# A change to a kernel

A Trainium2 kernel in raw Bass for eight cores. Each change is traced through the code before it is run; then its result is given, and at the end why.

## The inputs

From the reference program:

~~~python
D_MODEL = 1024
BATCH = 8
SEQ = 4096
DEPTH = 2
N_MIXERS = 2
D_FF = 2816
D_PLE = 256
CONV_WIDTH = 3
RET_HEADS = 4
RET_QK_DIM = D_MODEL // RET_HEADS
RET_V_DIM = 2 * RET_QK_DIM
RET_CHUNK = 128
ROPE_BASE = 10000.0
NORM_EPS = 1e-6
N_CONV_LAYERS = (DEPTH + N_MIXERS - 1) // N_MIXERS
N_RET_LAYERS = DEPTH // N_MIXERS
N_NORMS = 8
FFN1_PRE, FFN1_POST, MIX_PRE, MIX_POST, FFN2_PRE, FFN2_POST, PLE_PRE, PLE_POST = range(N_NORMS)
kernel_name = "hybrid_shortconv_retention_macaron"
def setup_inputs(seed: int = 0) -> dict:
    key = jax.random.key(seed)
    ks = jax.random.split(key, 16)
    f32 = jnp.float32
    def w(k, shape, fan_in):
        return jax.random.normal(k, shape, f32) * (fan_in ** -0.5)
    ret_in_width = 2 * RET_HEADS * RET_QK_DIM + 2 * RET_HEADS * RET_V_DIM
    return {
        "x": jax.random.normal(ks[0], (BATCH, SEQ, D_MODEL), f32),
        "p": jax.random.normal(ks[1], (DEPTH, BATCH, SEQ, D_PLE), f32),
        "norm_g": 1.0 + 0.05 * jax.random.normal(ks[2], (DEPTH, N_NORMS, D_MODEL), f32),
        "ffn1_w_gate": w(ks[3], (DEPTH, D_MODEL, D_FF), D_MODEL),
        "ffn1_w_up": w(ks[4], (DEPTH, D_MODEL, D_FF), D_MODEL),
        "ffn1_w_down": w(ks[5], (DEPTH, D_FF, D_MODEL), D_FF),
        "ffn2_w_gate": w(ks[6], (DEPTH, D_MODEL, D_FF), D_MODEL),
        "ffn2_w_up": w(ks[7], (DEPTH, D_MODEL, D_FF), D_MODEL),
        "ffn2_w_down": w(ks[8], (DEPTH, D_FF, D_MODEL), D_FF),
        "conv_w_in": w(ks[9], (N_CONV_LAYERS, D_MODEL, 3 * D_MODEL), D_MODEL),
        "conv_w": w(ks[10], (N_CONV_LAYERS, CONV_WIDTH, D_MODEL), CONV_WIDTH),
        "conv_w_out": w(ks[11], (N_CONV_LAYERS, D_MODEL, D_MODEL), D_MODEL),
        "ret_w_in": w(ks[12], (N_RET_LAYERS, D_MODEL, ret_in_width), D_MODEL),
        "ret_w_out": w(ks[13], (N_RET_LAYERS, RET_HEADS * RET_V_DIM, D_MODEL), RET_HEADS * RET_V_DIM),
        "ple_w_proj": w(ks[14], (DEPTH, D_PLE, D_MODEL), D_PLE),
        "ple_w_gate": w(ks[15], (DEPTH, D_MODEL, D_MODEL), D_MODEL),
    }
~~~

## The kernel

This version passes the check below. Parts that the changes do not touch are left out, as marked.

~~~python
import numpy as np
import concourse.bass as bass
import concourse.mybir as mybir
from concourse.bass_utils import run_bass_kernel_spmd
F32 = mybir.dt.float32
BF16 = mybir.dt.bfloat16
AF = mybir.ActivationFunctionType
ALU = mybir.AluOpType
P = 128
D = 1024
KC = D // P
DFF = 2816
FC = DFF // P
DPLE = 256
TT = 512
NB = TT // P
# ... lines 17 to 21 left out
N_CORES = 8
SEQ = 4096
NT = SEQ // TT
NBLK = SEQ // P
# ... lines 26 to 28 left out
SUBS = [("ffn", 0, 1, FFN1_POST, (0, MIX_PRE)), ("conv", 0, 0, MIX_POST, (0, FFN2_PRE)),
        ("ffn", 0, 2, FFN2_POST, (0, PLE_PRE)), ("ple", 0, 0, PLE_POST, (1, FFN1_PRE)),
        ("ffn", 1, 1, FFN1_POST, (1, MIX_PRE)), ("ret", 1, 0, MIX_POST, (1, FFN2_PRE)),
# ... lines 32 to 41 stand in the diff
    return [("pg", l, k) for k in range(KC)] + [("pp", l, k) for k in range(2)]
# ... lines 43 to 53 left out
SETF = FC // 2
SET = 7
STAGE = 2
SCRA = 7
# ... lines 58 to 64 stand in the diff
    plan = []
    def w(stage, units):
        assert len(units) % 2 == 0
        plan.extend(("w", tuple(units[i:i + 2]), stage) for i in range(0, len(units), 2))
# ... lines 69 to 78 stand in the diff
    def ple(l, stage):
        room(("px", l, 0), stage, 8)
# ... lines 81 to 104 left out
        self.unit = {}
# ... lines 106 to 138 left out
def hid_buffer(p):
    return p % 3 if p < NPAIR - 2 else 0 if p == NPAIR - 2 else 2
def hid_before(p):
    return max(n for n in range(p) if hid_buffer(n) == hid_buffer(p))
def schedule(ring):
    steps = []
    stage = [0]
    pace = [0, 0]
# ... lines 147 to 150 left out
    def stage_to(n):
        while staged[0] < min(n, len(names)):
            add("ls", staged[0])
            staged[0] += 1
    def stage_next():
        n = staged[0]
        if n < len(names) and n < staged[1] + STAGE and n > 0 and names[n][1] == names[n - 1][1]:
            stage_to(n + 1)
    normed = [0] * (LAST + 2)
    def add(*s):
        steps.append(s)
        if s[0] == "tail":
            normed[s[1] + 1] += 1
    def pump(most, held=None, ahead=False):
        while ring.next < len(ring.entries) and most > 0:
            ent = ring.entries[ring.next]
            if ent["stage"] > stage[0] + (1 if ahead else 0):
                return
            if any(o["left"] for o in ent["before"]):
                return
            if ent["name"][0] == "px" and ent["name"][2] < NT - 3 and normed[sub_of("ple", ent["name"][1], 0)] < NB * (ent["name"][2] + 1):
                return
            most -= 1
            ent["on"] = True
            ring.next += 1
            if ent["kind"] == "w":
                add("w", ent["id"], held or holder[0])
            elif ent["kind"] == "q":
                stage_to(ent["src"] + 1)
                add("q", ent["id"])
                staged[1] += 1
            elif ent["name"][0] == "p":
                add("p", *ent["name"][1:])
            elif ent["name"][0] == "px" and ent["name"][2] < NT - 3:
                add("px", ent["name"][1], ent["name"][2])
            elif ent["name"][0] == "hid":
                add("hl", ent["name"][1], ent["name"][2])
    def need_unit(u):
        ent = ring.unit[u][0] if u in ring.unit else ring.set[u] if u in ring.set else ring.room[u]
        while not ent["on"]:
            n = ring.next
            pump(1, None, True)
            assert ring.next > n, u
    def done(u):
        ent = ring.unit[u][0] if u in ring.unit else ring.set[u] if u in ring.set else ring.room[u]
        ent["left"] -= 1
# ... lines 197 to 199 left out
        pace[0] = 0 if t == 0 else 1 if t == NT - 1 else 3
    def tick(loads=True):
        stage_next()
        if not loads:
            pace[1] -= 1
        else:
            pump(2 if pace[0] else 1)
        pace[1] += 1
        if loads and pace[0] and pace[1] % pace[0] == 0:
            pump(2 if pace[0] == 1 else 1, None, True)
        for q in pend:
            q[0] -= 1
        due = [q for q in pend if q[0] <= 0]
        pend[:] = [q for q in pend if q[0] > 0]
        for q in due:
            add(*q[1])
# ... lines 216 to 228 stand in the diff
            for f in range(SETF):
                need_unit(("g", i, a, f))
# ... lines 231 to 241 stand in the diff
                    if f == 1:
# ... lines 243 to 249 stand in the diff
                    pump(1, None, True)
                elif k == 0 or f % 2 == 0:
                    pump(1)
            if s == NQ - 1:
# ... lines 254 to 306 stand in the diff
            need_unit(("hid", i, j))
        add("hl", i, 2)
        for part in range(3):
# ... lines 310 to 491 left out
        stage[0] = 9
# ... lines 493 to 525 left out
    add("xl", "pre", 0, 0)
# ... lines 527 to 541 stand in the diff
        stage[0] = STAGE_OF[i]
        pace[0] = 0
        after = SUBS[i + 1][0] if not last else None
# ... lines 545 to 559 left out
def xn_buffer(i, tag):
    kind = SUBS[i][0]
    if kind == "ffn":
        return (tag + SHIFT[i]) % 4
    if tag == 0 and kind != "ple":
        return 4
    if kind == "conv":
        return tag % 2
# ... lines 568 to 581 stand in the diff
        self.parts, self.quad = {}, {}
        self.hidden, self.hload = {}, {}
        self.rg, self.ro = Tally(), Tally()
        self.xb, self.xl_before, self.xout = {}, {}, {}
        self.xn = {}
        self.pair, self.freed = {}, []
        xbs, xouts, xns = [], [0] * 4, [0] * 5
        hids, hls = [0] * 4, [0] * 3
        def take(key, *frees):
            n = len(self.freed)
            self.pair[key] = n
            self.freed.append(frees)
        def store(i, bi):
            s = self.xb["res", i, bi][0]
            xouts[s] += 16
# ... lines 597 to 617 stand in the diff
                if s[3] == 0:
                    self.ts.mark(s[1:3])
            elif k == "q":
                name = ring.entries[s[1]]["name"]
                before = list(self.parts.values())[-1] if self.parts else (0, 0, 0)
# ... lines 623 to 631 stand in the diff
            elif k == "dq":
                self.dq.mark(s[1:])
# ... lines 634 to 691 left out
            elif k == "ro":
                take(s, ("xsum", len(self.post) + 1))
                self.ro.mark(s[1:])
# ... lines 695 to 709 stand in the diff
            return ("cow", self.cow[1, u[1]]) if u[1] < KC - 1 else ("co", self.co[1, NT - 1, NB - 1])
# ... lines 711 to 723 left out
    def set_left(self, name):
        if name[0] == "g":
            return [("gm", 7 * self.gq[name[1], name[2], NQ - 1, name[3]])]
        _, i, j = name
        return [("dqw", self.dqw[i, j])] if j < SETF - 1 else [("dm", 7 * self.dq[i, NPAIR - 1])]
# ... lines 729 to 737 stand in the diff
        return self.set_left(o["name"]) if o["kind"] == "q" else self.room_left(o["name"])
# ... lines 739 to 750 left out
def sub_of(kind, l, w):
    return next(i for i, s in enumerate(SUBS) if s[0] == kind and s[1] == l and s[2] == w)
def build(T=SEQ):
# ... lines 754 to 757 left out
    C = Counts(steps, ring)
    ENT = ring.entries
    SETS = list(ring.set)
    def din(name, shape):
        return nc.dram_tensor(name, list(shape), F32, kind="ExternalInput").ap()
# ... lines 763 to 775 left out
    xn_d = nc.dram_tensor("xn", [T, D], BF16, kind="Internal").ap()
    hid_d = nc.dram_tensor("hid", [NT, 2, P, FC, 2 * P], BF16, kind="Internal").ap()
# ... lines 778 to 782 left out
    def sbuf(name, shape, dt):
        return enter(nc.sbuf_tensor(name, [P] + list(shape), dt))
    xb = sbuf("xb", [4, D], F32)
    xo = sbuf("xo", [2, D], BF16)
    gr = sbuf("gr", [3, D], F32)
    junky = sbuf("junky", [D], BF16)
    junkx = sbuf("junkx", [D], BF16)
    stat = sbuf("stat", [32], F32)
    negh = sbuf("negh", [1], F32)
    ident = sbuf("ident", [P], BF16)
# ... lines 793 to 797 left out
    gtmp = sbuf("gtmp", [6, TT], F32)
# ... lines 799 to 801 left out
    psum = enter(nc.psum_tensor("ps", [P, 8, 512], F32))
    psum16 = psum.bitcast(BF16)
    def view(ap, shape):
        if len(shape) == 2:
            return ap.rearrange("p (a b) -> p a b", a=shape[0])
        if len(shape) == 3:
            return ap.rearrange("p (a b c) -> p a b c", a=shape[0], b=shape[1])
        return ap
# ... lines 810 to 819 left out
    def room_b16(name, off, *shape):
        n = int(np.prod(shape))
        at = ring.room[name]["slot"] * CELL + off // 2
        return view(wring[:, at:at + n], shape)
    def unit(u):
# ... lines 825 to 841 stand in the diff
        return {1: tbuf[2], 2: x0[:, 0:4], 3: x1[:, 0:4], 4: tbuf[0], 5: x1[:, 4:8],
# ... lines 843 to 852 left out
    stage = [view(stg[:, j], (2, 2, TT)) for j in range(STAGE)]
# ... lines 854 to 874 left out
    on = [gtmp[:, 2 + 2 * j:4 + 2 * j].rearrange("p a b -> p (a b)").bitcast(BF16).rearrange("p (n e) -> p n e", n=NB) for j in range(2)]
# ... lines 876 to 885 left out
    BS, BO, BP, BD = 0, 1, 3, 6
# ... lines 887 to 892 left out
    def pair_of(key):
        return 2 * (C.pair[key] % 4)
    def both(b):
# ... lines 896 to 908 stand in the diff
    s_w = [enter(nc.semaphore("s_w%d" % j)) for j in range(NLOAD)]
    s_stg = [enter(nc.semaphore("s_stg%d" % j)) for j in range(STAGE)]
    s_hst = [enter(nc.semaphore("s_hst%d" % j)) for j in range(4)]
    s_hld = [enter(nc.semaphore("s_hld%d" % j)) for j in range(3)]
    s_xin = [enter(nc.semaphore("s_xin%d" % j)) for j in range(4)]
    s_xout = [enter(nc.semaphore("s_xout%d" % j)) for j in range(4)]
    s_xno = [enter(nc.semaphore("s_xno%d" % j)) for j in range(2)]
    s_xni = [enter(nc.semaphore("s_xni%d" % j)) for j in range(5)]
# ... lines 917 to 919 left out
    s_ktm = [enter(nc.semaphore("s_ktm%d" % j)) for j in range(2)]
# ... lines 921 to 936 stand in the diff
        for o in ent["before"]:
            for name, n in C.left(o):
                eng.wait_ge(S[name], n)
    def tables_free(eng, j):
        for bi in range(NBLK - 4 + 2 * j, NBLK - 2 + 2 * j):
# ... lines 942 to 948 left out
    def tensor(pe):
        def landed(u):
            ent = ring.unit[u][0]
            pe.wait_ge(s_w[ent["sem"]], ent["landed"])
# ... lines 953 to 977 stand in the diff
            k = NQ * a + s
            b0, b1 = pair_of(("gq", *key, 0)), pair_of(("gq", *key, 1))
            x = moving(i, k)
            w = weight_set("g", *key[:2], f)
            ts = 5 * (C.ts[i, k] - 1)
# ... lines 983 to 989 stand in the diff
            products = ((5, W5, b0 + 1, True, 0), (4, W4, b1, True, 3), (1, W1, b0, True, 4), (6, W6, b1 + 1, True, 1),
                        (3, W3, b0 + 1, False, 2), (2, W2, b1, False, 0), (7, W7, b0, False, 5))
            for n, (operand, wk, bank, begin, summed_at) in enumerate(products):
# ... lines 993 to 998 left out
                for c in range(4):
                    ins = pe.matmul(psum[:, bank], w[:, wk, c * P:(c + 1) * P], x[operand][:, c], start=begin and c == 0, stop=c == 3,
                                    skip_group_check=True)
                ins.then_inc(S["gm"], 1)
        def down(i, p):
            q = C.dq[i, p]
            b0, b1 = pair_of(("dq", i, p, 0)), pair_of(("dq", i, p, 1))
# ... lines 1006 to 1101 left out
        pj = [0]
# ... lines 1103 to 1201 left out
        def gates(t, c):
# ... lines 1203 to 1210 left out
            wt = unit(("rg", c))
            for k in range(KC):
                ins = pe.matmul(psum[:, bb + c % 2], wt[:, k * P:(k + 1) * P], xn[0][:, k], start=k == 0, stop=k == KC - 1)
            ins.then_inc(S["rg"], 1)
        def ret_out(i, t, n):
            b = pair_of(("ro", i, t, n))
            banks_free(("ro", i, t, n))
            for c in range(4 * H):
# ... lines 1219 to 1222 left out
                wt = unit(("ro", c))
                for hf in range(2):
                    ins = pe.matmul(psum[:, b + hf], yr[c // 8][:, c % 8, n * P:(n + 1) * P], wt[:, hf * 512:(hf + 1) * 512],
                                    start=c == 0, stop=c == 4 * H - 1)
                if c == 4 * H - 1:
                    ins.then_inc(S["ro"], 1)
                elif t == NT - 1 and n == NB - 1:
# ... lines 1230 to 1251 stand in the diff
                down(*s[1:])
            elif k == "ci":
# ... lines 1254 to 1271 left out
    def scalar(act):
        def pre_squares(r, slot):
            if r > 1:
                act.wait_ge(S["xsq"], r - 1)
            act.activation(junkx[:], xb[:, slot], AF.Square, scale=1.0 / 32.0,
                           accum_out=stat[:, 12 + r % 4:13 + r % 4]).then_inc(S["xsq"], 1)
        def down_squares(i, bi):
            q = C.post[i, bi]
            act.wait_ge(S["fix"], 4 * C.dq[i, bi // 2] - (0 if bi % 2 else 2))
            if q > 1:
                act.wait_ge(S["ysq"], q - 1)
            else:
                act.wait_ge(S["warm"], 1)
            act.activation(junky[:], both(pair_of(("dq", i, bi // 2, bi % 2))), AF.Square, scale=2.0 / 32.0,
# ... lines 1286 to 1293 stand in the diff
                act.wait_ge(S["oso%d" % (hd % 2)], 16 * (hd // 2))
            act.wait_ge(S["or"], c + 1)
            act.activation(on[hd % 2][:, n], psum[:, BO + n % 2], AF.Copy,
                           scale=stat[:, 28 + c % 2:29 + c % 2]).then_inc(S["on"], 1)
# ... lines 1298 to 1303 left out
        def half(c, j):
# ... lines 1305 to 1308 left out
            else:
                g = 2 * n + j
                u = 8 * NT * H + g
                act.wait_ge(S["pj"], u + 1)
                act.wait_ge(S["k0"], 2 * NT * H)
# ... lines 1314 to 1328 stand in the diff
            if k == "first":
                n = s[1]
# ... lines 1331 to 1361 stand in the diff
                if q > 2:
                    act.wait_ge(S["hq"], 2 * (q - 2))
                act.wait_ge(S["gm"], 7 * (q - 1) + 1)
                act.activation(m5[q % 2], psum[:, b0 + 1], AF.Copy).then_inc(S["gc"], 1)
                act.wait_ge(S["gm"], 7 * (q - 1) + 2)
                act.activation(m4[q % 2], psum[:, b1], AF.Copy).then_inc(S["gc"], 1)
# ... lines 1368 to 1371 left out
                before = s[1:]
# ... lines 1373 to 1376 left out
            elif k == "q":
# ... lines 1378 to 1382 left out
                for at, src in ((W4, w[:, 1, 1]), (W3, w[:, 0, 0])) if name[0] == "g" else ((W5, w[:, 1, 1]), (W2, w[:, 0, 0])):
# ... lines 1384 to 1393 stand in the diff
                q = C.dq[i, p]
# ... lines 1395 to 1404 stand in the diff
                        act.wait_ge(S["fix"], 4 * (q - 2))
                    act.wait_ge(S["dm"], 7 * (q - 1) + 1)
                    act.activation(m5[p % 2], psum[:, b0 + 1], AF.Copy).then_inc(S["dmc"], 1)
                elif part == 1:
                    act.wait_ge(S["dm"], 7 * (q - 1) + 2)
                    act.activation(m4[p % 2], psum[:, b1], AF.Copy).then_inc(S["dmc"], 1)
# ... lines 1411 to 1486 left out
            elif k == "rg":
# ... lines 1488 to 1494 left out
                act.activation(sgb[n % 4], psum[:, pair_of(("rg", t, c - c % 2)) + c % 2], AF.Silu).then_inc(S["gs"], 1)
    def vector(dve):
# ... lines 1497 to 1504 stand in the diff
            dve.scalar_tensor_tensor(out=xo[:, (r - 1) % 2], in0=xb[:, slot], scalar=stat[:, 20 + r % 4:21 + r % 4],
                                     in1=gr[:, gs], op0=ALU.mult, op1=ALU.mult).then_inc(S["xo"], 1)
        def post(i, bi, y):
            q = C.post[i, bi]
            slot, landed = C.xb["res", i, bi]
            gs, gn = gain_slot(1 + 2 * i)
# ... lines 1511 to 1516 left out
            dve.tensor_tensor(out=xb[:, slot], in0=y, in1=xb[:, slot], op=ALU.add).then_inc(S["xsum"], 1)
        def turn_first(hd, g, j):
# ... lines 1519 to 1522 left out
            cs = cst[t % 2]
# ... lines 1524 to 1553 left out
        def gated_early(g):
# ... lines 1555 to 1557 left out
            dve.tensor_tensor(out=yr[0][:, g], in0=sga[g % 3], in1=ot[:, g], op=ALU.mult).then_inc(S["gy"], 1)
        rot2 = [None]
        dve.memset(negh[:], -0.5).then_inc(S["init"], 1)
# ... lines 1561 to 1581 stand in the diff
                tags = [xn_buffer(i, 2 * n), xn_buffer(i, 2 * n + 1)]
# ... lines 1583 to 1592 stand in the diff
                        b, c = C.xout[o[1], o[2]]
                        dve.wait_ge(s_xout[b], c)
                    else:
                        dve.wait_ge(S["gm"], 7 * C.gq[i, (n - 2) // NQ, (n - 2) % NQ, SETF - 1])
# ... lines 1597 to 1610 left out
            elif k == "gq":
                i, a, t, f = s[1:]
                q = C.gq[s[1:]]
                b0, b1 = pair_of((*s, 0)), pair_of((*s, 1))
                r5, r1 = m5[q % 2], m1[q % 2]
                gm, gf, gl = 7 * (q - 1), 4 * (q - 1), 2 * (q - 1)
# ... lines 1617 to 1621 left out
                dve.tensor_tensor(out=r1, in0=r1, in1=psum[:, b1], op=ALU.subtract).then_inc(S["gf"], 1)
                dve.wait_ge(S["gf"], gf + 2)
                dve.tensor_tensor(out=r1, in0=psum[:, b1 + 1], in1=r1, op=ALU.add).then_inc(S["gf"], 1)
                dve.wait_ge(S["gm"], gm + 7)
# ... lines 1626 to 1632 stand in the diff
                elif first < 4:
                    for bi in (NBLK - 2, NBLK - 1):
                        j, c = xn_stored(i, bi)
                        dve.wait_ge(s_xno[j], c)
                else:
# ... lines 1638 to 1647 stand in the diff
                name = ent["name"]
# ... lines 1649 to 1658 left out
            elif k == "sum":
                i, p, part = s[1:]
# ... lines 1661 to 1715 left out
                dve.tensor_copy(out=u[:, 0:2], in_=halo[:, m]).then_inc(S["ch0"], 1)
                dve.wait_ge(S["ci2"], c)
                dve.wait_ge(S["cc"], c)
                dve.tensor_tensor(out=u[:, 2:TT + 2], in0=tmp, in1=psum[:, b + 1], op=ALU.mult).then_inc(S["cu"], 1)
                dve.wait_ge(S["cu"], c)
                dve.tensor_copy(out=halo[:, m], in_=u[:, TT:TT + 2]).then_inc(S["ch"], 1)
# ... lines 1722 to 1729 left out
                dve.tensor_tensor(out=bvt[:, m], in0=tmp, in1=psum[:, bb], op=ALU.mult).then_inc(S["bv"], 1)
# ... lines 1731 to 1799 left out
    def gpsimd(pool):
# ... lines 1801 to 1807 left out
        def post(i, bi):
            q = C.post[i, bi]
            eps = 4.0 * EPS if SUBS[i][0] == "ffn" else EPS
            rsqrt(q % 4, 4 + q % 4, 8 + q % 4, eps, "ysq", q, None, "ya", "yr")
        def pre(i, bi):
# ... lines 1813 to 1824 stand in the diff
                    pool.wait_ge(S[name], n)
# ... lines 1826 to 1910 left out
    def sync(sp):
# ... lines 1912 to 1917 stand in the diff
                    sp.wait_ge(S["yn"], C.post[(o - 1) // 2, NBLK - 1])
                else:
                    sp.wait_ge(S["xo"], max(C.pre[o // 2, b] for b in range(NBLK)))
            sp.dma_start(out=gr[:, gs], in_=ng_d[l, n]).then_inc(s_gr[gs], 16)
        def load_x(kind, i, bi):
            slot, _ = C.xb[kind, i, bi]
            o = C.xl_before[kind, i, bi]
            if o is not None:
                if o[0] == "pre":
                    sp.wait_ge(S["xo"], C.pre[0, o[2]])
                else:
                    os_, on_ = C.xout[o[1], o[2]]
# ... lines 1930 to 1936 stand in the diff
                sp.wait_ge(s_xout[fs], fn)
# ... lines 1938 to 1940 left out
            sp.dma_start(out=xb[:, slot], in_=blk(x_d if i == 0 else xs_d, bi)).then_inc(s_xin[slot], 16)
# ... lines 1942 to 1948 left out
        def load_xn(i, tag):
            kind = SUBS[i][0]
            b, _ = C.xn[i, tag]
            t = tag
# ... lines 1953 to 1963 stand in the diff
                    elif tag < 3:
                        sp.wait_ge(S["ci0"], C.ci[i - 1, NT - 3 + tag, KC - 1])
                    else:
                        sp.wait_ge(S["co"], C.co[i - 1, NT - 1, NB - 1])
# ... lines 1968 to 2009 left out
        def load_hidden(i, p):
# ... lines 2011 to 2019 stand in the diff
            hidden_stored(sp, i, p // 2)
            sp.dma_start(out=hid[i, hid_buffer(p)], in_=hid_d[p // 2, p % 2]).then_inc(s_hld[hid_buffer(p)], 16)
        def store_x(i, bi):
            slot, _ = C.xb["res", i, bi]
            sp.wait_ge(S["xsum"], C.post[i, bi])
            sp.dma_start(out=blk(y_d if i == LAST else xs_d, bi), in_=xb[:, slot]).then_inc(s_xout[slot], 16)
        def store_xn(i, bi):
            s, n = xn_stored(i, bi)
            sp.wait_ge(S["xo"], C.pre[i, bi])
            sp.dma_start(out=blk(xn_d, bi), in_=xo[:, s]).then_inc(s_xno[s], 16)
# ... lines 2030 to 2034 left out
        def turn_k(hd):
# ... lines 2036 to 2038 left out
            if hd >= 2:
                sp.wait_ge(S["bd"], 4 * hd - 4)
# ... lines 2041 to 2043 left out
        for s in steps:
# ... lines 2045 to 2052 stand in the diff
                load_xn(*s[1:])
            elif k == "px":
# ... lines 2055 to 2057 left out
            elif k == "small":
                sp.dma_start(out=cw[:], in_=cw_d).then_inc(S["small"], 16)
# ... lines 2060 to 2067 stand in the diff
                    store_xn(s[1] + 1, s[2])
            elif k == "pe":
# ... lines 2070 to 2105 left out
        for slot in range(4):
# ... lines 2107 to 2113 left out
    for cm in reversed(cms):
        cm.__exit__(None, None, None)
    return nc
def make_consts(T):
# ... lines 2118 to 2132 left out
    cs = np.stack([np.cos(ang), np.sin(ang), -np.sin(ang)], axis=1).astype(f32)
    return {"c_ident": np.eye(P, dtype=f32), "c_mask": mask.reshape(P, H * P), "c_dk": dk, "c_eq": eq, "c_cs": cs}
def pack_weights(w):
    out = []
    def cols(m, c0, n):
# ... lines 2138 to 2146 stand in the diff
            return w["conv_w_out"][0][u[1] * P:(u[1] + 1) * P]
# ... lines 2148 to 2168 left out
    def cols(m, c0, n):
        return m[:, c0:c0 + n].reshape(-1, P, n).transpose(1, 0, 2).reshape(P, -1)
# ... lines 2171 to 2202 left out
    res = run_bass_kernel_spmd(nc, in_maps_of(inputs, SEQ, N_CORES), core_ids=list(range(N_CORES)), trace=False)
    out = np.stack([np.asarray(r["y"]) for r in res.results], axis=0)
    return out.astype(np.float32)
~~~

## The check

Each version is built for the chip and then run in the instruction-level simulator with its race detector on. The run must end, and the outputs must be finite and agree with the reference within bounds. A version can fail by a data race, a semaphore race, a deadlock, NaN or inf, wrong values, a read of memory that it has not written, or a refusal by the build. The simulator fills memory that was never written with NaN and refuses most reads of bytes that still belong to an earlier tile.

## Change 1, to the kernel above

~~~diff
--- before.py
+++ after.py
@@ -32,10 +32,7 @@
         ("ffn", 1, 2, FFN2_POST, (1, PLE_PRE)), ("ple", 1, 0, PLE_POST, None)]
 LAST = len(SUBS) - 1
 STAGE_OF = (0, 2, 3, 5, 6, 8, 10, 12)
-FIRST_LAG = 13
 SHIFT = {0: 0, 2: 3, 4: 0, 6: 3}
-def ffn_units(l, w):
-    return [("gu", w, l, f, g) for f in range(FC) for g in (0, 1)]
 def conv_units():
     return [("ci", m, j) for m in range(KC) for j in (1, 2, 0)] + [("co", m) for m in range(KC)]
 def ple_units(l):
@@ -58,7 +55,6 @@
 SCRB = 4
 NPX = 5
 NPAIR = NBLK // 2
-QUADS = (2, 4, 6)
 NQ = NT // 2
 ON_POOL = {"g": 3, "d": 2}
 def weight_plan():
@@ -69,10 +65,7 @@
     def room(name, stage, cells):
         plan.append(("s", name, stage, cells))
     def ffn(i, l, k, stage):
-        if i in QUADS:
-            plan.extend(("q", ("g", i, a, f), stage) for a in (0, 1) for f in range(SETF))
-        else:
-            w(stage, ffn_units(l, k))
+        plan.extend(("q", ("g", i, a, f), stage) for a in (0, 1) for f in range(SETF))
         room(("hid", i, 1), stage + 1, FC // 2)
         room(("hid", i, 0), stage + 1, FC // 2)
         plan.extend(("q", ("d", i, j), stage + 1) for j in range(SETF))
@@ -216,13 +209,6 @@
     def flush():
         while pend:
             tick(False)
-    def gate_up(i, l, w, t, f):
-        for g in (0, 1):
-            need_unit(("gu", w, l, f, g))
-        add("gu", i, t, f)
-        if t == NT - 1:
-            for g in (0, 1):
-                done(("gu", w, l, f, g))
     def quads(i):
         for k in range(2 * NQ):
             a, s = divmod(k, NQ)
@@ -231,11 +217,19 @@
                 add("gq", i, a, s, f)
                 if s == NQ - 1 and f > 0:
                     done(("g", i, a, f - 1))
+                n = SETF * k + f
+                if i == 0 and n < NBLK - 2 * NB:
+                    if 2 * NB + 2 + n < NBLK:
+                        add("xl", "pre", 0, 2 * NB + 2 + n)
+                    add("pre", 2 * NB + n)
                 if k < 2 * NQ - 1:
-                    if f in (1, 3):
-                        add("xn", i, 2 * (k + 1) + (f == 3))
-                    if f >= SETF - 4 and f != SETF - 3:
-                        add("ts", i, k + 1, max(f - SETF + 3, 0))
+                    first = i == 0 and k == 0
+                    if f in ((4, 8) if first else (1, 3)):
+                        add("xn", i, 2 * (k + 1) + (f == (8 if first else 3)))
+                    if f == (SETF - 2 if first else SETF - 4):
+                        add("ts", i, k + 1, 0)
+                    if f >= SETF - 2:
+                        add("ts", i, k + 1, f - SETF + 3)
                 else:
                     if 1 <= f < 4:
                         add("xl", "res", i, f - 1)
@@ -243,7 +237,7 @@
                         need_unit(("hid", i, 0))
                     if 5 <= f < 8:
                         add("sum", i, 0, f - 5)
-                if k == 1 and f == 4:
+                if i > 0 and k == 1 and f == 4:
                     add("gain", 2 + 2 * i)
                 tick(False)
                 if k == 2 * NQ - 1:
@@ -254,53 +248,13 @@
                 done(("g", i, a, SETF - 1))
         add("xl", "res", i, 3)
     def first_sums(i, part):
-        if i in QUADS:
+        if SUBS[i][0] == "ffn":
             add("ts", i, 0, part)
     def ffn(i, l, w, nxt, after):
-        if i in QUADS:
-            quads(i)
-        for s in range(0 if i in QUADS else NT // 2):
-            t = 2 * s
-            lag = FIRST_LAG if i == 0 and s == 0 else 0
-            pace[0] = 0 if s == 0 else 1 if s == NT // 2 - 1 else 3
-            for f in range(FC + lag):
-                if f < FC:
-                    gate_up(i, l, w, t, f)
-                if i == 0 and s == 0:
-                    if 2 <= f < 6:
-                        add("hold", f)
-                        add("xl", "pre", 0, NB + f - 2)
-                    if 7 <= f < 11:
-                        add("pre", NB + f - 7)
-                    if 8 <= f < 12:
-                        add("turn", f - 8)
-                    if f == 14:
-                        add("hold", f)
-                    if 18 <= f < 26:
-                        add("pre", 2 * NB + f - 18)
-                    if 14 <= f < 22:
-                        add("xl", "pre", 0, 2 * NB + f - 14)
-                    if f == 14:
-                        add("gain", 1)
-                        add("gain", 2)
-                    if f in (25, 30):
-                        add("xn", 0, 2 if f == 25 else 3)
-                elif i == 0 and t + 2 < NT:
-                    if 4 <= f < 12:
-                        add("pre", (t + 2) * NB + f - 4)
-                    if f < 8:
-                        add("xl", "pre", 0, (t + 2) * NB + f)
-                    if f in (12, 16):
-                        add("xn", 0, t + 2 + (f == 16))
-                if f >= lag:
-                    gate_up(i, l, w, t + 1, f - lag)
-                if t + 2 == NT and 13 <= f < 21 and f % 2 == 1:
-                    add("xl", "res", i, (f - 13) // 2)
-                if t + 2 == NT and f == FC - 4:
-                    need_unit(("hid", i, 0))
-                    for part in range(3):
-                        add("sum", i, 0, part)
-                tick()
+        quads(i)
+        if i == 0:
+            add("gain", 1)
+            add("gain", 2)
         for j in range(SETF):
             need_unit(("d", i, j))
         for j in range(2):
@@ -527,15 +481,20 @@
     add("gain", 0)
     for n in range(1, NB):
         add("xl", "pre", 0, n)
-    for n in range(NB):
+    for n in range(2 * NB):
+        if n == 1:
+            stage_to(1)
+        if n == 3:
+            stage_to(2)
         add("first", n)
-        if n == 0:
-            pump(1, "lead")
-        if n == 2:
-            pump(1, "held")
-        if n == 3:
-            pump(8, "held")
-    add("fcopy", NB - 1)
+        if n + NB < 2 * NB + 2:
+            add("xl", "pre", 0, n + NB)
+        if n in (4, 6):
+            need_unit(("g", 0, 0, n // 2 - 2))
+            stage_next()
+    add("fcopy", 2 * NB - 1)
+    for part in range(3):
+        add("ts", 0, 0, part)
     add("small",)
     for i, (kind, l, w, npost, pre) in enumerate(SUBS):
         last = pre is None
@@ -568,14 +527,12 @@
     if kind == "ple":
         return 2 if tag == NT - 2 else 3
     return tag % 2 if tag < NT else 0
-def hidden_buffer(t, f):
-    return t % 2 * 2 + f // 2 % 2
 class Tally(dict):
     def mark(self, key):
         self[key] = len(self) + 1
 class Counts:
     def __init__(self, steps, ring):
-        self.gu, self.dq, self.ci, self.co, self.pm = Tally(), Tally(), Tally(), Tally(), Tally()
+        self.dq, self.ci, self.co, self.pm = Tally(), Tally(), Tally(), Tally()
         self.post, self.pre = Tally(), Tally()
         self.dqw, self.cow, self.pmw, self.row = Tally(), Tally(), Tally(), Tally()
         self.sums, self.sets, self.gq, self.ts = Tally(), Tally(), Tally(), Tally()
@@ -597,21 +554,15 @@
             self.xout[i, bi] = (s, xouts[s])
         for s in steps:
             k = s[0]
-            if k == "gu":
-                self.gu.mark(s[1:])
-                take(s, ("hh", len(self.gu)))
-                if s[3] % 2:
-                    b = hidden_buffer(*s[2:])
-                    hids[b] += 16
-                    self.hidden[s[1], s[2], s[3] // 2] = (b, hids[b])
-            elif k == "turn":
-                take(s, ("fx", NB + s[1] + 1))
+            if k == "hl":
+                hls[hid_buffer(s[2])] += 16
+                self.hload[s[1:]] = hls[hid_buffer(s[2])]
             elif k == "gq":
                 self.gq.mark(s[1:])
                 q = len(self.gq)
                 take((*s, 0), ("hq", 2 * q - 1))
                 take((*s, 1), ("hq", 2 * q))
-                b = (q - 1) % 4
+                b = (q - 1) % (3 if s[1] == 0 else 4)
                 hids[b] += 16
                 self.quad[s[1:]] = (b, hids[b])
             elif k == "ts":
@@ -623,9 +574,6 @@
                 self.sets.mark(name)
                 n = ON_POOL[name[0]]
                 self.parts[name] = (before[0] + n, before[1] + 5 - n, before[2] + 2)
-            elif k == "hl":
-                hls[hid_buffer(s[2])] += 16
-                self.hload[s[1:]] = hls[hid_buffer(s[2])]
             elif k == "sum":
                 if s[3] == 0:
                     self.sums.mark(s[1:3])
@@ -695,15 +643,12 @@
                 if s[2] == NT - 1 and s[3] == NB - 1:
                     for c in range(4 * H - 1):
                         self.row.mark(c)
-        self.first_freed = [(("fx", n + 1),) for n in range(4)]
+        self.first_freed = [(("fx", NB + n + 1),) for n in range(4)]
     def before(self, key):
         n = self.pair[key]
         return self.freed[n - 4] if n >= 4 else self.first_freed[n]
     def unit_left(self, u):
         k = u[0]
-        if k == "gu":
-            i = sub_of("ffn", u[2], u[1])
-            return "up", self.gu[i, NT - 1, u[3]]
         if k == "ci":
             return "ci0", self.ci[1, NT - 1, u[1]]
         if k == "co":
@@ -729,9 +674,7 @@
     def set_formed(self, name):
         return list(zip(("qw", "qd", "qa"), self.parts[name]))
     def rows_read(self, i, k):
-        if i in QUADS:
-            return "gm", 7 * self.gq[i, k // NQ, k % NQ, SETF - 1]
-        return "up", self.gu[i, 2 * (k - NQ) + 1, FC - 1]
+        return "gm", 7 * self.gq[i, k // NQ, k % NQ, SETF - 1]
     def left(self, o):
         if o["kind"] == "w":
             return [self.unit_left(u) for u in o["name"]]
@@ -825,17 +768,21 @@
         at = ring.unit[u][1]
         return wring[:, at:at + UNIT]
     xn = [scr_b16(8192 * j, KC, TT) for j in range(4)] + [view(stg[:, 0].bitcast(BF16), (KC, TT))]
-    sg = [gtmp[:, j] for j in range(2)]
-    hs = [gtmp[:, 2 + j].bitcast(BF16).rearrange("p (h f t) -> p h f t", h=2, f=2) for j in range(4)]
     m5 = [gtmp[:, j] for j in range(2)]
     m4 = [gtmp[:, 2 + j] for j in range(2)]
     m1 = [gtmp[:, 4 + j] for j in range(2)]
     hid = {(i, j): room_b16(("hid", i, j), 0, FC, 2 * P) for i in (0, 2, 4, 6) for j in range(2)}
     for i in (0, 2, 4, 6):
         hid[i, 2] = view(tb[:, 0:FC * 2 * P], (FC, 2 * P))
-    hsq = [view(ap, (2, 2, 2 * P)) for ap in (junky[:], junkx[:], xo[:, 0], xo[:, 1])]
+    hsq = {(0, 0): junky[:], (0, 1): gr[:, 2, 0:512].bitcast(BF16), (0, 2): gr[:, 2, 512:1024].bitcast(BF16)}
+    for i in (2, 4, 6):
+        for j, ap in enumerate((junky[:], junkx[:], xo[:, 0], xo[:, 1])):
+            hsq[i, j] = ap
+    hsq = {key: view(ap, (2, 2, 2 * P)) for key, ap in hsq.items()}
     tbuf = [view(tb[:, 4 * TT * j:4 * TT * (j + 1)], (4, TT)) for j in range(3)]
     def spare(i):
+        if i == 0:
+            return view(gr[:, 1].bitcast(BF16), (4, TT))
         return view(xb[:, C.xb["res", i, 3][0]].bitcast(BF16), (4, TT))
     def moving(i, k):
         x0, x1 = xn[xn_buffer(i, 2 * k)], xn[xn_buffer(i, 2 * k + 1)]
@@ -896,13 +843,13 @@
         return psum[:, b:b + 2].rearrange("p a b -> p (a b)")
     S = {}
     for name in (
-            "tr", "gate", "up", "dm", "ci1", "ci0", "ci2", "co", "pgm", "pm", "pj", "sk", "bd", "in", "rg", "ro",
+            "tr", "dm", "ci1", "ci0", "ci2", "co", "pgm", "pm", "pj", "sk", "bd", "in", "rg", "ro",
             "dqw", "cow", "pmw", "row",
             "qw", "qd", "qa", "sv", "hsum", "fix", "dmc",
             "gm", "gc", "gv", "gf", "gl", "hq", "tsum",
-            "warm", "ysq", "xsq", "fx", "sg", "cc", "cm", "sgm", "v", "on", "osq", "sb", "gs",
+            "warm", "ysq", "xsq", "fx", "cc", "cm", "sgm", "v", "on", "osq", "sb", "gs",
             "ya", "yr", "xa", "xr", "oa", "or",
-            "init", "yn", "xsum", "xo", "hh", "ch0", "cu", "ch", "c1", "c2", "bv", "e",
+            "init", "yn", "xsum", "xo", "ch0", "cu", "ch", "c1", "c2", "bv", "e",
             "st", "sup", "rb0", "rc", "rb1", "rbk", "k1", "k0", "gy",
             "id", "small", "mask", "ot", "oso0", "oso1"):
         S[name] = enter(nc.semaphore("s_" + name))
@@ -921,16 +868,11 @@
     s_cs = [enter(nc.semaphore("s_cs%d" % j)) for j in range(2)]
     def xn_stored(i, bi):
         n = C.pre[i, bi] - 1
-        return n % 2, 16 * ((n - 2 * NB) // 2 + 1)
+        return n % 2, 16 * (n // 2 + 1)
     def hidden_stored(eng, i, t):
-        if i in QUADS:
-            for f in range(SETF - 4, SETF):
-                b, n = C.quad[i, 1, t // 2, f]
-                eng.wait_ge(s_hst[b], n)
-        else:
-            for f in (SETF - 2, SETF - 1):
-                b, n = C.hidden[i, t, f]
-                eng.wait_ge(s_hst[b], n)
+        for f in range(SETF - 4, SETF):
+            b, n = C.quad[i, 1, t // 2, f]
+            eng.wait_ge(s_hst[b], n)
     def staged(eng, n):
         eng.wait_ge(s_stg[n % STAGE], 16 * (n // STAGE + 1))
     def set_free(eng, ent):
@@ -953,25 +895,6 @@
         def banks_free(key):
             for name, n in C.before(key):
                 pe.wait_ge(S[name], n)
-        def gate_up(i, t, f):
-            _, l, w, _, _ = SUBS[i]
-            b = pair_of(("gu", i, t, f))
-            xt = xn[xn_buffer(i, t)]
-            if f == 0 and (i, t) == (0, 1):
-                pe.wait_ge(S["fx"], 2 * NB)
-            elif f == 0 and (i, t) != (0, 0):
-                s, n = C.xn[i, t]
-                pe.wait_ge(s_xni[s], n)
-            if f == 0 and (i, t) == (0, 0):
-                pe.wait_ge(S["fx"], NB)
-            banks_free(("gu", i, t, f))
-            for g in (0, 1):
-                if t == 0:
-                    landed(("gu", w, l, f, g))
-                wt = unit(("gu", w, l, f, g))
-                for k in range(KC):
-                    ins = pe.matmul(psum[:, b + g], wt[:, k * P:(k + 1) * P], xt[:, k], start=k == 0, stop=k == KC - 1)
-                ins.then_inc(S["up" if g else "gate"], 1)
         def quad(i, a, s, f):
             key = (i, a, s, f)
             q = C.gq[key]
@@ -983,7 +906,9 @@
             if s == 0:
                 for name, n in C.set_formed(("g", i, a, f)):
                     pe.wait_ge(S[name], n)
-            if f == 0:
+            if f == 0 and (i, k) == (0, 0):
+                pe.wait_ge(S["fx"], 2 * NB)
+            elif f == 0:
                 for tag in (2 * k, 2 * k + 1):
                     b, n = C.xn[i, tag]
                     pe.wait_ge(s_xni[b], n)
@@ -1230,22 +1155,14 @@
                     ins.then_inc(S["row"], 1)
         for s in steps:
             k = s[0]
-            if k == "turn":
-                pe.wait_ge(S["xo"], C.pre[0, NB + s[1]])
-                banks_free(s)
-                for m in range(KC):
-                    ins = pe.transpose(psum16[:, pair_of(s), m * P:(m + 1) * P], xo[:, s[1] % 2, m * P:(m + 1) * P], ident[:])
-                ins.then_inc(S["tr"], 1)
-            elif k == "first":
+            if k == "first":
                 n = s[1]
                 if n == 0:
                     pe.wait_ge(S["id"], 16)
                 pe.wait_ge(S["xo"], n + 1)
                 for m in range(KC):
-                    ins = pe.transpose(psum16[:, 2 * n, m * P:(m + 1) * P], xo[:, n % 2, m * P:(m + 1) * P], ident[:])
+                    ins = pe.transpose(psum16[:, 2 * (n % NB) + n // NB, m * P:(m + 1) * P], xo[:, n % 2, m * P:(m + 1) * P], ident[:])
                 ins.then_inc(S["tr"], 1)
-            elif k == "gu":
-                gate_up(*s[1:])
             elif k == "gq":
                 quad(*s[1:])
             elif k == "dq":
@@ -1286,8 +1203,8 @@
                            accum_out=stat[:, q % 4:q % 4 + 1]).then_inc(S["ysq"], 1)
         def first_copy(m):
             act.wait_ge(S["tr"], m + 1)
-            act.activation(xn[0][:, :, m * P:(m + 1) * P],
-                           psum16[:, 2 * m].rearrange("p (k t) -> p k t", k=KC), AF.Copy).then_inc(S["fx"], 1)
+            act.activation(xn[m // NB][:, :, m % NB * P:(m % NB + 1) * P],
+                           psum16[:, 2 * (m % NB) + m // NB].rearrange("p (k t) -> p k t", k=KC), AF.Copy).then_inc(S["fx"], 1)
         def scaled_out(c):
             hd, n = divmod(c, NB)
             if n == 0 and hd >= 2:
@@ -1314,15 +1231,11 @@
                 if g >= 3:
                     act.wait_ge(S["gy"], g - 2)
                 act.activation(sga[g % 3], psum[:, proj_bank(u)], AF.Silu).then_inc(S["gs"], 1)
-        def store_hidden(i, t, f):
-            b, n = C.hidden[i, t, f // 2]
-            act.wait_ge(S["hh"], C.gu[i, t, f])
-            act.dma_start(out=hid_d[t, :, :, f - 1:f + 1].rearrange("h p f t -> p h f t"), in_=hs[b]).then_inc(s_hst[b], 16)
         def store_quad(i, a, s, f):
             b, n = C.quad[i, a, s, f]
             act.wait_ge(S["hq"], 2 * C.gq[i, a, s, f])
             act.dma_start(out=hid_d[2 * s:2 * s + 2, :, :, SETF * a + f].rearrange("t h p e -> p t h e"),
-                          in_=hsq[b]).then_inc(s_hst[b], 16)
+                          in_=hsq[i, b]).then_inc(s_hst[b], 16)
         before = None
         for s in steps:
             k = s[0]
@@ -1331,31 +1244,18 @@
                 if n == 0:
                     act.wait_ge(S["init"], 1)
                     act.activation(junky[:, 0:1], negh[:], AF.Square).then_inc(S["warm"], 1)
-                act.wait_ge(s_xin[n], 16)
-                pre_squares(n + 1, n)
+                slot, landed = C.xb["pre", 0, n]
+                act.wait_ge(s_xin[slot], landed)
+                pre_squares(n + 1, slot)
                 if n > 1:
                     first_copy(n - 2)
-            elif k == "turn":
-                act.wait_ge(S["tr"], NB + s[1] + 1)
-                act.activation(xn[1][:, :, s[1] * P:(s[1] + 1) * P],
-                               psum16[:, pair_of(s)].rearrange("p (k t) -> p k t", k=KC), AF.Copy).then_inc(S["fx"], 1)
             elif k == "fcopy":
-                first_copy(NB - 2)
-                first_copy(NB - 1)
+                first_copy(s[1] - 1)
+                first_copy(s[1])
             elif k == "pre":
                 slot, n = C.xb["pre", 0, s[1]]
                 act.wait_ge(s_xin[slot], n)
                 pre_squares(C.pre[0, s[1]], slot)
-            elif k == "gu":
-                c = C.gu[s[1:]]
-                b = pair_of(s)
-                act.wait_ge(S["gate"], c)
-                if c > 2:
-                    act.wait_ge(S["hh"], c - 2)
-                act.activation(sg[c % 2], psum[:, b], AF.Silu).then_inc(S["sg"], 1)
-                if before is not None and before[2] % 2:
-                    store_hidden(*before)
-                before = s[1:]
             elif k == "gq":
                 q = C.gq[s[1:]]
                 b0, b1 = pair_of((*s, 0)), pair_of((*s, 1))
@@ -1384,10 +1284,7 @@
                     act.activation(o[:, at], src, AF.Copy).then_inc(S["qa"], 1)
             elif k == "sum":
                 if s[2] == 1 and s[3] == 0:
-                    if s[1] in QUADS:
-                        store_quad(*before)
-                    else:
-                        store_hidden(*before)
+                    store_quad(*before)
                     before = None
             elif k == "cp":
                 i, p, part = s[1:]
@@ -1395,10 +1292,7 @@
                 b0, b1 = pair_of(("dq", i, p, 0)), pair_of(("dq", i, p, 1))
                 if part == 0:
                     if p == 0:
-                        if i in QUADS:
-                            act.wait_ge(S["hq"], 2 * C.gq[i, 1, NQ - 1, SETF - 1])
-                        else:
-                            act.wait_ge(S["hh"], C.gu[i, NT - 1, FC - 1])
+                        act.wait_ge(S["hq"], 2 * C.gq[i, 1, NQ - 1, SETF - 1])
                         hidden_stored(act, i, NT - 2)
                         hidden_stored(act, i, NT - 1)
                     elif p > 1:
@@ -1497,8 +1391,8 @@
         def pre_scale(r, slot, gain):
             if 3 <= r <= 2 * NB + 2:
                 dve.wait_ge(S["tr"], r - 2)
-            elif r > 2 * NB + 2:
-                dve.wait_ge(s_xno[(r - 1) % 2], 16 * ((r - 2 * NB - 3) // 2 + 1))
+            if r >= 3:
+                dve.wait_ge(s_xno[(r - 1) % 2], 16 * ((r - 3) // 2 + 1))
             gs, gn = gain_slot(gain)
             dve.wait_ge(s_gr[gs], gn)
             dve.wait_ge(S["xr"], r)
@@ -1561,21 +1455,9 @@
         for s in steps:
             k = s[0]
             if k == "first":
-                pre_scale(s[1] + 1, s[1], 0)
+                pre_scale(s[1] + 1, C.xb["pre", 0, s[1]][0], 0)
             elif k == "pre":
                 pre_scale(C.pre[0, s[1]], C.xb["pre", 0, s[1]][0], 0)
-            elif k == "gu":
-                c = C.gu[s[1:]]
-                b = pair_of(s)
-                i, t, f = s[1:]
-                dve.wait_ge(S["up"], c)
-                dve.wait_ge(S["sg"], c)
-                if f % 2 == 0:
-                    hb, hn = C.hidden[i, t, f // 2]
-                    if hn > 16:
-                        dve.wait_ge(s_hst[hb], hn - 16)
-                dve.tensor_tensor(out=hs[hidden_buffer(t, f)][:, :, f % 2], in0=sg[c % 2].rearrange("p (h t) -> p h t", h=2),
-                                  in1=psum[:, b + 1].rearrange("p (h t) -> p h t", h=2), op=ALU.mult).then_inc(S["hh"], 1)
             elif k == "ts":
                 i, n, part = s[1:]
                 x = moving(i, n)
@@ -1583,10 +1465,15 @@
                 b11, b21, b12, b22 = xn[tags[0]][:, 0:4], xn[tags[0]][:, 4:8], xn[tags[1]][:, 0:4], xn[tags[1]][:, 4:8]
                 ts = 5 * (C.ts[i, n] - 1)
                 if part == 0:
-                    for j in range(2):
-                        b, c = C.xn[i, 2 * n + j]
-                        dve.wait_ge(s_xni[b], c)
-                    if n == 0:
+                    if (i, n) == (0, 0):
+                        dve.wait_ge(S["fx"], 2 * NB)
+                    else:
+                        for j in range(2):
+                            b, c = C.xn[i, 2 * n + j]
+                            dve.wait_ge(s_xni[b], c)
+                    if i == 0 and n < 2:
+                        pass
+                    elif n == 0:
                         dve.wait_ge(S["dm"], 7 * C.dq[i - 2, NPAIR - 1])
                     elif n == 1:
                         o = C.xl_before["res", i, 3]
@@ -1626,7 +1513,11 @@
                 dve.tensor_tensor(out=r5, in0=psum[:, b0], in1=r5, op=ALU.add).then_inc(S["gf"], 1)
                 b, n = C.quad[s[1:]]
                 first = q - C.gq[i, 0, 0, 0]
-                if first == 0:
+                if i == 0 and first < 3:
+                    dve.wait_ge(S["warm"], 1)
+                elif i == 0:
+                    dve.wait_ge(s_hst[b], n - 16)
+                elif first == 0:
                     dve.wait_ge(S["ysq"], C.post[i - 1, NBLK - 1])
                 elif first == 1:
                     dve.wait_ge(S["xsq"], C.pre[i, NBLK - 1])
@@ -1638,10 +1529,10 @@
                     dve.wait_ge(s_hst[b], n - 16)
                 dve.wait_ge(S["gl"], gl + 1)
                 dve.wait_ge(S["gf"], gf + 3)
-                dve.tensor_tensor(out=hsq[b][:, 1], in0=psum[:, b0 + 1].rearrange("p (h t) -> p h t", h=2),
+                dve.tensor_tensor(out=hsq[i, b][:, 1], in0=psum[:, b0 + 1].rearrange("p (h t) -> p h t", h=2),
                                   in1=r1.rearrange("p (h t) -> p h t", h=2), op=ALU.mult).then_inc(S["hq"], 1)
                 dve.wait_ge(S["gl"], gl + 2)
-                dve.tensor_tensor(out=hsq[b][:, 0], in0=psum[:, b1].rearrange("p (h t) -> p h t", h=2),
+                dve.tensor_tensor(out=hsq[i, b][:, 0], in0=psum[:, b1].rearrange("p (h t) -> p h t", h=2),
                                   in1=r5.rearrange("p (h t) -> p h t", h=2), op=ALU.mult).then_inc(S["hq"], 1)
             elif k == "q":
                 ent = ENT[s[1]]
@@ -1813,12 +1704,7 @@
             r = C.pre[i, bi]
             rsqrt(12 + r % 4, 16 + r % 4, 20 + r % 4, EPS, "xsq", r, None, "xa", "xr")
         def load(ent, held):
-            if held == "lead":
-                pool.wait_ge(s_xin[0], 16)
-            elif held == "held":
-                for n in range(NB - 1):
-                    pool.wait_ge(s_xin[n], 16)
-            elif held == "cs":
+            if held == "cs":
                 pool.wait_ge(s_cs[0], 16)
             for o in ent["before"]:
                 for name, n in C.left(o):
@@ -1912,6 +1798,11 @@
         def load_gain(j):
             l, n = (0, FFN1_PRE) if j == 0 else (SUBS[(j - 1) // 2][1], SUBS[(j - 1) // 2][3]) if j % 2 else SUBS[j // 2 - 1][4]
             gs, _ = gain_slot(j)
+            if j in (1, 2):
+                name, m = C.rows_read(0, 2 * NQ - 1)
+                sp.wait_ge(S[name], m)
+            if j == 2:
+                hidden_stored(sp, 0, NT - 1)
             if j >= 3:
                 o = j - 3
                 if o % 2:
@@ -1930,7 +1821,7 @@
                     sp.wait_ge(s_xout[os_], on_)
                     if o[1] != LAST:
                         sp.wait_ge(S["xo"], C.pre[o[1] + 1, o[2]])
-            if i in QUADS and bi == 3:
+            if SUBS[i][0] == "ffn" and i > 0 and bi == 3:
                 sp.wait_ge(S["gm"], 7 * C.gq[i, 1, NQ - 1, SETF - 1] - 3)
             if i > 0:
                 fs, fn = C.xout[i - 1, bi]
@@ -1953,11 +1844,9 @@
             if kind == "ffn":
                 before = SUBS[i - 1][0] if i > 0 else None
                 t = tag % NT
-                if tag >= 4 and i in QUADS:
+                if tag >= 4:
                     name, n = C.rows_read(i, tag // 2 - 2)
                     sp.wait_ge(S[name], n)
-                elif tag >= 4:
-                    sp.wait_ge(S["up"], C.gu[i, tag - 4, FC - 1])
                 elif before == "conv":
                     if tag == 0:
                         sp.wait_ge(S["dm"], 7 * C.dq[i - 2, NPAIR - 1])
@@ -2011,9 +1900,8 @@
             if p < 2:
                 room_free(("hid", i, p))
             elif p == 2:
-                if i in QUADS:
-                    name, n = C.rows_read(i, 2 * NQ - 1)
-                    sp.wait_ge(S[name], n)
+                name, n = C.rows_read(i, 2 * NQ - 1)
+                sp.wait_ge(S[name], n)
             else:
                 sp.wait_ge(S["dm"], 7 * C.dq[i, hid_before(p)] - 3)
                 sp.wait_ge(S["hsum"], 5 * C.sums[i, hid_before(p)])
@@ -2045,8 +1933,6 @@
             k = s[0]
             if k == "gain":
                 load_gain(s[1])
-            elif k == "hold":
-                sp.wait_ge(S["gate"], C.gu[0, 0, s[1]])
             elif k == "xl":
                 load_x(*s[1:])
             elif k == "xn":
@@ -2060,8 +1946,9 @@
                 sp.dma_start(out=dkh[:], in_=c_dk).then_inc(S["small"], 16)
                 sp.dma_start(out=eq[:], in_=c_eq).then_inc(S["small"], 16)
             elif k == "pre":
-                if s[1] >= 2 * NB:
-                    store_xn(0, s[1])
+                store_xn(0, s[1])
+            elif k == "first":
+                store_xn(0, s[1])
             elif k == "tail":
                 store_x(*s[1:])
                 if s[1] != LAST:
@@ -2138,9 +2025,6 @@
         return m[:, c0:c0 + n].reshape(-1, P, n).transpose(1, 0, 2).reshape(P, -1)
     def one(u):
         k = u[0]
-        if k == "gu":
-            m = w["ffn%d_w_%s" % (u[1], "up" if u[4] else "gate")][u[2]]
-            return cols(m, u[3] * P, P)
         if k == "ci":
             return cols(w["conv_w_in"][0], u[2] * D + u[1] * P, P)
         if k == "co":
~~~

### Trace

1. The diff, hunk by hunk.
 - Constants: `FIRST_LAG`, `ffn_units` and `QUADS` go. Sub-layer 0 takes `("q", ("g", 0, a, f))` plan entries instead of `gu` units.
 - `quads`: for i=0 it adds `xl pre`/`pre` steps per `gq`, other `xn` and `ts` places for k=0, and no gain step at k=1.
 - `first_sums`, `ffn`: every ffn uses quads; gains 1 and 2 come after `quads(0)`.
 - Prologue: eight `first` steps, loads up to block 9, early `stage_to`/`need_unit`, `fcopy` 7, `ts` 0,0.
 - `Counts`: `gu` and `turn` go; the `hl` branch moves; the hidden store buffer is `(q-1) % 3` for i=0; `first_freed` waits `fx` NB+n+1.
 - Views: `hsq[i, b]`, with `junky` and two halves of `gr[:, 2]` for i=0; `spare(0)` is `gr[:, 1]`.
 - Semaphores `gate`, `up`, `sg`, `hh` go; the `xn_stored` count starts at block 0.
 - PE: `gate_up` and `turn` go; the first quad waits `fx` 8; transposes use bank `2 * (n % NB) + n // NB`.
 - ACT: `first_copy` covers xn[0] and xn[1]; `store_quad` takes `hsq[i, b]`.
 - DVE: `pre_scale` waits `s_xno` from r=3; `ts` and `gq` get i=0 cases.
 - Pool: the `lead`/`held` waits go. SP: gain waits, `load_x`, `load_xn`, hidden loads; `hold` goes; `first` and every `pre` now store xn. Packing loses `gu`.

2. Prologue PSUM. Transposes n=0..3 use banks 0,2,4,6 and n=4..7 use 1,3,5,7. Each is one 1024-element bf16 row, 2 KiB, so one bank. No bank repeats. Pair n's first quad user waits `fx` NB+n+1, which follows both copies, since ACT issues them in order 0..7 and a count of 5+n includes copy n. `quad` also waits `fx` 8 at (0,0). This closes.

3. The `xo` buffers. Block n sits in `xo[:, n % 2]`. At r=3 DVE waits `tr` 1 and `s_xno[0]` ≥ 16*((3-3)//2+1) = 16, the store of block 0. At r=4 it waits `s_xno[1]` ≥ 16. At r=9, `tr` 7 and `s_xno[0]` ≥ 64, the fourth even store (block 6). `xn_stored` gives 16*(n//2+1), so block 6 gives 64: the two formulas agree.

4. Prologue loads. After `first` n the step `xl pre 0 n+4` comes for n<6, so blocks 4..9. With four slots, block 4 waits `xo` of block 0, already produced before that point on SP. At n=4 `need_unit(("g",0,0,0))` emits q 0, with stages 0 and 1 issued before `first` 1 and `first` 3. Stage load 2 then follows q 0, whose workers depend only on earlier steps in the printed lines. No cycle is found here.

5. Do the new i=0 hidden buffers clash? `gr[:, 2, 0:512]` is 512 fp32, which is 1024 bf16, as view (2, 2, 256) needs; `junky` also has 1024. `gr[:, 1]` is 2048 bf16 for (4, 512). Gain 1 waits `rows_read(0, 7)`; gain 2 also waits `hidden_stored(sp, 0, NT - 1)`. Its last four f cover all three buffers. The first write into `junky` waits `warm`. ACT's first `cp` waits the stores before later squares use `junky`. There are 8*11 = 88 quads in i=0, and 88 % 4 = 0, so i=2 still starts at buffer 0 with `first == 0`.

6. The `pre` steps against the `xn` loads. Per quad, n = 11k+f; the lines emit `add("pre", 2 * NB + n)` for n<24, after the matching `xl` of block 10+n. That load waits `xo` of block 6+n, already earlier in the list. After the `pre` at n, blocks up to 8+n have a store step on SP, since SP now runs `store_xn(0, s[1])` for each `pre`. A tag t holds blocks 4t..4t+3.
 - k=0: `if f in ((4, 8) if first else (1, 3))`. Tag 2 (blocks 8..11) is loaded at f=4, where `pre` has reached 12. Tag 3 (12..15) at f=8, where it has reached 16. Both stores stand earlier.
 - k=1, f=1: n=12, `pre` has reached 20; tag 4 needs 16..19. Earlier again.
 - k=1, f=3: n=14, `pre` has reached 22; tag 5 needs 20..23. Block 23 is `pre` 2*4+15, emitted at n=15, that is f=4.
 - k=2, f=1: n=23, `pre` has reached 31; tags 6 and 7 are covered.
 So one load stands before one of its own stores in the step list.

7. Does anything move block 23 forward? `add` appends immediately; these steps do not pass through `pend`. The `pre` at n=14 is `pre` 22, and the load of tag 5 follows in the same f iteration. On SP the loop `for s in steps` runs `load_xn(0, 5)` and, only at the next f, `store_xn(0, 23)`. Both are SP instructions. A wait on the issuing sequencer stands before the DMA behind it, as the Trainium skill's DMA page says: DMA engines do not wait on semaphores, the issuing sequencer does.

8. What does `load_xn(0, 5)` wait for? The printed wait is `rows_read(0, 0)`, which frees buffer 1 (5 % 4) after the quads of k=0. The lines that wait for the DRAM rows to have been stored are among those left out. The replaced schedule placed all eight `pre` steps at f 4..11 and the xn loads at 12 and 16, so it satisfied such a wait.
 - If the wait is there, through `xn_stored(0, 23)`: n=23, `s_xno[1]` ≥ 16*12 = 192. The twelfth odd store is block 23 itself, which sits behind the wait on SP. SP never passes.
 - If it were absent, the load would read the `xn_d` rows of block 23 with no order against their store.
 Either case fails; `xn_stored` exists for the first kind of wait.

9. Consequence of the first case: DVE's `ts(0, 2)` waits `s_xni` for tag 5, PE waits for quad k=2's operands, and SP issues neither the block 23 store nor further loads. The needed count cannot come from another engine, since only `store_xn` increments `s_xno`. This holds on every schedule.

10. Remaining places. In pass a=1, tags 8.. reuse t=0,1, whose rows are in DRAM because `first` now stores them. `set_left` keeps its form; `rows_read` and the hidden waits keep the form they had for the quads, now for i=0 too.

11. Weighing. The prologue banks, gain storage and hidden buffers close on printed lines. The certain fault is tag 5 loaded at n=14 while block 23's store is queued at n=15 on the same SP queue. The forecast is that SP waits for its own later store and the run stops; an unordered read is the lesser alternative if the unseen wait differs.

Verdict before the run: it deadlocks (chance of passing: 5 in 100).

### Result

The version deadlocked.

~~~text
DeadlockException: Deadlock detected!
simulate(): machine quiescent with 5 timeline(s) still parked — deadlock:
  Core 0: SP waits for an instruction of its own.
  Core 0: SP is stuck at I-57091 (EventSemaphore, just before kernel.py:1890): s_xno1 (Sem221) is 176 and must be >= 192. SP I-57096 (DMACopy, kernel.py:1917) would add 16, but comes 5 instructions after this wait, on the same engine; 116 more instructions would add to it.
  Core 0: PE is stuck at I-777 (EventSemaphore, just before kernel.py:925): s_gc (Sem126) is 54 and must be >= 55. ACT I-28639 (Activation, kernel.py:1265) would add 1, but comes 5 instructions after I-28634, where ACT is stuck; 1001 more instructions would add to it.
  Core 0: ACT is stuck at I-28634 (EventSemaphore, just before kernel.py:1193): s_xin1 (Sem213) is 96 and must be >= 112. SP I-57094 (DMACopy, kernel.py:1832) would add 16, but comes 3 instructions after I-57091, where SP is stuck; 65 more instructions would add to it.
  Core 0: PL is stuck at I-51180 (EventSemaphore, just before kernel.py:1694): s_xsq (Sem134) is 25 and must be >= 26. ACT I-28636 (Activation, kernel.py:1193) would add 1, but comes 2 instructions after I-28634, where ACT is stuck; 230 more instructions would add to it.
  Core 0: DVE is stuck at I-38066 (EventSemaphore, just before kernel.py:1399): s_xno1 (Sem221) is 176 and must be >= 192. SP I-57096 (DMACopy, kernel.py:1917) would add 16, but comes 5 instructions after I-57091, where SP is stuck; 116 more instructions would add to it.
~~~

## Trying a fix

Steps 6 to 8 found it: SP waits for `s_xno1` 192, block 23's store, five instructions ahead of that store. A repair must load tag 5 at f=4. The same kind of slip may follow `quads(0)`: gain 2 waits for a store that ACT issues after later staging.

~~~diff
--- before.py
+++ after.py
@@ -225,6 +225,7 @@
                 if k < 2 * NQ - 1:
                     first = i == 0 and k == 0
-                    if f in ((4, 8) if first else (1, 3)):
-                        add("xn", i, 2 * (k + 1) + (f == (8 if first else 3)))
+                    places = (4, 8) if first else (1, 4) if i == 0 else (1, 3)
+                    if f in places:
+                        add("xn", i, 2 * (k + 1) + (f == places[1]))
                     if f == (SETF - 2 if first else SETF - 4):
                         add("ts", i, k + 1, 0)
@@ -253,7 +254,4 @@
     def ffn(i, l, w, nxt, after):
         quads(i)
-        if i == 0:
-            add("gain", 1)
-            add("gain", 2)
         for j in range(SETF):
             need_unit(("d", i, j))
@@ -261,4 +259,7 @@
             need_unit(("hid", i, j))
         add("hl", i, 2)
+        if i == 0:
+            add("gain", 1)
+            add("gain", 2)
         for part in range(3):
             add("sum", i, 1, part)
~~~

At k=1, f=4, block 23's store precedes tag 5's load, and `ts` follows at f=7. ACT can likely reach sum 1 and store the last quad while SP waits. The steps after `hl` 2 are left out, and a later fault in the new buffers or gain slots may have been hidden. The printed orders favour a pass. Chance of passing: 72 in 100.

The patched version passed the check.

The pass confirms that the load of tag 5 at f=4 cures the deadlock; the patched version was not run on a chip. "must load tag 5 at f=4" is too narrow: f=5 or 6 also lies between the store and `ts`. "The same kind of slip" guessed at left-out lines: no run showed gain 2 to hang, or tested its move alone. The patch also moves more than tag 5: in sub-layer 0 the second load of every k from 1 to 6 (tags 5, 7, 9, 11, 13 and 15) now stands one quad later, though only tag 5 stood ahead of a store it needed. Both gains also stand later in the list.

## Why change 1 failed

SP takes its steps in order, so a load that waits for a store from its own queue needs that store's step earlier in the list; this comes from the code and the message. Before the change each `xn` step of sub-layer 0 stood behind the last `pre` of its group. A chip would hang too: the Trainium skill's DMA page puts a DMA's semaphore wait on the issuing sequencer.

The trace in hindsight. The forecast was right, by the real cause: steps 6 to 8 placed tag 5 at n=14 and block 23's store at n=15, with 192 as the count.

Step 8 is false in "all eight `pre` steps at f 4..11 and the xn loads at 12 and 16": for s=0 they were at 18 to 25, the loads at 25 and 30.

Step 9 is false in "DVE's `ts(0, 2)` waits `s_xni` for tag 5, PE waits for quad k=2's operands": DVE stops earlier on `s_xno1` ≥ 192, PE on `s_gc` ≥ 55.

Step 8 rested on a left-out wait; the message shows that the wait exists, so its unordered-read branch does not arise.

To carry over. When stores and the loads that read them back are re-spaced in one in-order DMA-issuing queue, check for each load that the store of its last block stands earlier in the step list; here only the second load of k=1 came too early, by one quad.
